# Feed-forward stage: second-half token sums moved from the Vector engine to GpSimd, one token split per unit, and earlier loads for the tail of the down projection

A Trainium2 kernel in raw Bass, reviewed for correctness before it was run.

## The reference

~~~python
import math
import jax, jax.numpy as jnp
from jax import lax
import numpy as np
D_MODEL = 1024
BATCH = 1
SEQ = 2048
DEPTH = 1
DEC_BATCH = 8
DEC_SEQ = 8
PAST_LEN = 1024
PAGE_SIZE = 128
D_MIX = D_MODEL
H_M = 5
HD_M = 128
D_M = H_M * HD_M
H_A = 6
HD_A = 64
D_A = H_A * HD_A
CONV_W = 4
MLSTM_CHUNK = 64
DILATED_PATTERNS = ((128, 1), (512, 4), (2048, 16))
MAX_WINDOW = 2048
D_FF = ((8 * D_MODEL + 767) // 768) * 256
N_IN = 4 * D_M + 2 * H_M + 3 * D_A
EPS = 1e-6
kernel_name = "hymba_mlstm_dilated_swa_decoder_step"
def rms_norm(x, g):
    xf = x.astype(jnp.float32)
    y = xf * lax.rsqrt(jnp.mean(xf * xf, axis=-1, keepdims=True) + EPS)
    return (y * g.astype(jnp.float32)).astype(x.dtype)
def alibi_slopes():
    return 2.0 ** (-8.0 * jnp.arange(1, H_A + 1, dtype=jnp.float32) / H_A)
def causal_conv(u, buf, w):
    T = u.shape[1]
    cat = jnp.concatenate([buf.astype(u.dtype), u], axis=1)
    out = sum(cat[:, i:i + T] * w[i] for i in range(CONV_W))
    return out, cat[:, T:]
def mlstm_chunkwise(q, k, v, ig, lf, C0, n0, m0):
    B, T, H, D = q.shape
    lc = math.gcd(T, MLSTM_CHUNK)
    nc = T // lc
    f32 = jnp.float32
    def chunks(a):
        a = a.astype(f32)
        return jnp.swapaxes(a.reshape((B, nc, lc) + a.shape[2:]), 0, 1)
    causal = jnp.tril(jnp.ones((lc, lc), dtype=bool))
    def step(carry, inp):
        C, n, m = carry
        qc, kc, vc, ic, fc = inp
        b = jnp.swapaxes(jnp.cumsum(fc, axis=1), 1, 2)
        ih = jnp.swapaxes(ic, 1, 2)
        dlog = jnp.where(causal, b[..., :, None] - b[..., None, :] + ih[..., None, :], -jnp.inf)
        inter = b + m[..., None]
        mt = jnp.maximum(inter, jnp.max(dlog, axis=-1))
        s = jnp.einsum('bthd,bshd->bhts', qc, kc) * jnp.exp(dlog - mt[..., None])
        e_inter = jnp.exp(inter - mt)
        num = jnp.einsum('bhts,bshd->bhtd', s, vc) + e_inter[..., None] * jnp.einsum('bhvk,bthk->bhtv', C, qc)
        den = jnp.sum(s, axis=-1) + e_inter * jnp.einsum('bhk,bthk->bht', n, qc)
        h = num / jnp.maximum(jnp.abs(den), jnp.exp(-mt))[..., None]
        b_last = b[..., -1]
        wlog = b_last[..., None] - b + ih
        m_new = jnp.maximum(b_last + m, jnp.max(wlog, axis=-1))
        w = jnp.exp(wlog - m_new[..., None])
        decay = jnp.exp(b_last + m - m_new)
        C_new = decay[..., None, None] * C + jnp.einsum('bhs,bshv,bshk->bhvk', w, vc, kc)
        n_new = decay[..., None] * n + jnp.einsum('bhs,bshk->bhk', w, kc)
        return (C_new, n_new, m_new), jnp.swapaxes(h, 1, 2)
    init = (C0.astype(f32), n0.astype(f32), m0.astype(f32))
    (C, n, m), hs = lax.scan(step, init, (chunks(q), chunks(k), chunks(v), chunks(ig), chunks(lf)))
    h = jnp.swapaxes(hs, 0, 1).reshape(B, T, H, D)
    return h, C, n, m
def combine_patterns(outs, lses):
    w = jax.nn.softmax(jnp.stack(lses, axis=0), axis=0)
    return jnp.sum(w[..., None] * jnp.stack(outs, axis=0), axis=0)
def dilated_attention_prompt(q, k, v, slopes):
    B, S, H, D = q.shape
    f32 = jnp.float32
    scale = HD_A ** -0.5
    outs, lses = [], []
    for win, dil in DILATED_PATTERNS:
        nw = win // dil
        L = S // dil
        nb = -(-L // nw)
        lp = nb * nw
        def to_blocks(a):
            a = jnp.transpose(a.reshape(B, L, dil, H, D), (0, 2, 1, 3, 4))
            a = jnp.pad(a, ((0, 0), (0, 0), (0, lp - L), (0, 0), (0, 0)))
            return a.reshape(B, dil, nb, nw, H, D)
        qb, kb, vb = to_blocks(q), to_blocks(k), to_blocks(v)
        pad_prev = ((0, 0), (0, 0), (1, 0), (0, 0), (0, 0), (0, 0))
        kc = jnp.concatenate([jnp.pad(kb, pad_prev)[:, :, :-1], kb], axis=3)
        vc = jnp.concatenate([jnp.pad(vb, pad_prev)[:, :, :-1], vb], axis=3)
        qi = jnp.arange(nw)[:, None]
        ki = jnp.arange(2 * nw)[None, :]
        dist = qi + nw - ki
        band = (dist >= 0) & (dist <= nw)
        valid = band[None] & ((jnp.arange(nb)[:, None, None] > 0) | (ki[None] >= nw))
        bias = -slopes[:, None, None] * (dist * dil).astype(f32)[None]
        s = jnp.einsum('brnqhd,brnkhd->brnhqk', qb, kc).astype(f32) * scale + bias
        s = jnp.where(valid[:, None], s, -jnp.inf)
        mx = jnp.max(s, axis=-1, keepdims=True)
        p = jnp.exp(s - mx)
        den = jnp.sum(p, axis=-1)
        o = jnp.einsum('brnhqk,brnkhd->brnqhd', p, vc.astype(f32)) / jnp.moveaxis(den, 3, 4)[..., None]
        lse = jnp.moveaxis(mx[..., 0] + jnp.log(den), 3, 4)
        o = jnp.transpose(o.reshape(B, dil, lp, H, D)[:, :, :L], (0, 2, 1, 3, 4)).reshape(B, S, H, D)
        lse = jnp.transpose(lse.reshape(B, dil, lp, H)[:, :, :L], (0, 2, 1, 3)).reshape(B, S, H)
        outs.append(o)
        lses.append(lse)
    return combine_patterns(outs, lses)
def dilated_attention_sample(q, k_all, v_all, slopes):
    B, T, H, D = q.shape
    f32 = jnp.float32
    scale = HD_A ** -0.5
    wb = k_all.shape[1] - T
    outs, lses = [], []
    for win, dil in DILATED_PATTERNS:
        nw = win // dil
        j = jnp.arange(nw + 1)
        idx = wb + jnp.arange(T)[:, None] - j[None, :] * dil
        valid = idx >= 0
        idx = jnp.maximum(idx, 0)
        kg = k_all[:, idx]
        vg = v_all[:, idx]
        bias = -slopes[:, None, None] * (j * dil).astype(f32)[None, None, :]
        s = jnp.einsum('bthd,btjhd->bhtj', q, kg).astype(f32) * scale + bias
        s = jnp.where(valid, s, -jnp.inf)
        mx = jnp.max(s, axis=-1, keepdims=True)
        p = jnp.exp(s - mx)
        den = jnp.sum(p, axis=-1)
        o = jnp.einsum('bhtj,btjhd->bthd', p, vg.astype(f32)) / jnp.swapaxes(den, 1, 2)[..., None]
        lse = jnp.swapaxes(mx[..., 0] + jnp.log(den), 1, 2)
        outs.append(o)
        lses.append(lse)
    return combine_patterns(outs, lses)
def hybrid_layer(x, params, conv_buf, C0, n0, m0, kv_past):
    (g_mix_pre, g_mix_post, g_ffn_pre, g_ffn_post, w_in, b_gates, w_conv, g_mh,
     w_out, w_gate, w_up, w_down) = params
    B, T, _ = x.shape
    f32 = jnp.float32
    a = rms_norm(x, g_mix_pre)
    z = a @ w_in
    cuts = [2 * D_M, 3 * D_M, 4 * D_M, 4 * D_M + 2 * H_M,
            4 * D_M + 2 * H_M + D_A, 4 * D_M + 2 * H_M + 2 * D_A]
    qk_pre, v_m, o_m, gates, q_a, k_a, v_a = jnp.split(z, cuts, axis=-1)
    qk, new_conv = causal_conv(qk_pre, conv_buf, w_conv)
    qk = jax.nn.silu(qk)
    q_m = qk[..., :D_M].reshape(B, T, H_M, HD_M)
    k_m = qk[..., D_M:].reshape(B, T, H_M, HD_M) * (HD_M ** -0.5)
    gates = gates.astype(f32) + b_gates.astype(f32)
    h_m, C, n, m = mlstm_chunkwise(q_m, k_m, v_m.reshape(B, T, H_M, HD_M),
                                   gates[..., :H_M], jax.nn.log_sigmoid(gates[..., H_M:]),
                                   C0, n0, m0)
    h_m = rms_norm(h_m.astype(x.dtype), g_mh.reshape(H_M, HD_M)).reshape(B, T, D_M)
    h_m = jax.nn.sigmoid(o_m) * h_m
    q_a = q_a.reshape(B, T, H_A, HD_A)
    k_a = k_a.reshape(B, T, H_A, HD_A)
    v_a = v_a.reshape(B, T, H_A, HD_A)
    slopes = alibi_slopes()
    if kv_past is None:
        h_a = dilated_attention_prompt(q_a, k_a, v_a, slopes)
        kv_new = jnp.stack([k_a, v_a], axis=2)[:, T - min(MAX_WINDOW, T):]
    else:
        k_all = jnp.concatenate([kv_past[:, :, 0].astype(k_a.dtype), k_a], axis=1)
        v_all = jnp.concatenate([kv_past[:, :, 1].astype(v_a.dtype), v_a], axis=1)
        h_a = dilated_attention_sample(q_a, k_all, v_all, slopes)
        kv_new = jnp.stack([k_a, v_a], axis=2)
    mix = jnp.concatenate([h_m, h_a.astype(x.dtype).reshape(B, T, D_A)], axis=-1) @ w_out
    x = x + rms_norm(mix, g_mix_post)
    hf = rms_norm(x, g_ffn_pre)
    f = (jax.nn.silu(hf @ w_gate) * (hf @ w_up)) @ w_down
    x = x + rms_norm(f, g_ffn_post)
    return x, kv_new, C, n, m, new_conv
def setup_inputs(seed: int = 0) -> dict:
    key = jax.random.key(seed)
    ks = jax.random.split(key, 24)
    f32 = jnp.float32
    wb = min(MAX_WINDOW, PAST_LEN)
    def nrm(k, shape, s=1.0):
        return s * jax.random.normal(k, shape, f32)
    return {
        "x_prompt": nrm(ks[0], (BATCH, SEQ, D_MODEL)),
        "x_sample": nrm(ks[1], (DEC_BATCH, DEC_SEQ, D_MODEL)),
        "cache_kv": nrm(ks[2], (DEPTH, DEC_BATCH, wb, 2, H_A, HD_A)),
        "state_C": nrm(ks[3], (DEPTH, DEC_BATCH, H_M, HD_M, HD_M), 0.05),
        "state_n": nrm(ks[4], (DEPTH, DEC_BATCH, H_M, HD_M), 0.1),
        "state_m": nrm(ks[5], (DEPTH, DEC_BATCH, H_M), 0.5),
        "state_conv": nrm(ks[6], (DEPTH, DEC_BATCH, CONV_W - 1, 2 * D_M)),
        "g_mix_pre": 1.0 + nrm(ks[7], (DEPTH, D_MODEL), 0.02),
        "g_mix_post": 1.0 + nrm(ks[8], (DEPTH, D_MODEL), 0.02),
        "g_ffn_pre": 1.0 + nrm(ks[9], (DEPTH, D_MODEL), 0.02),
        "g_ffn_post": 1.0 + nrm(ks[10], (DEPTH, D_MODEL), 0.02),
        "w_in": nrm(ks[11], (DEPTH, D_MODEL, N_IN), D_MODEL ** -0.5),
        "b_gates": jnp.concatenate(
            [nrm(ks[12], (DEPTH, H_M), 0.1),
             jnp.linspace(3.0, 6.0, H_M, dtype=f32)[None] + nrm(ks[13], (DEPTH, H_M), 0.1)], axis=-1),
        "w_conv": nrm(ks[14], (DEPTH, CONV_W, 2 * D_M), CONV_W ** -0.5),
        "g_mh": 1.0 + nrm(ks[15], (DEPTH, D_M), 0.02),
        "w_out": nrm(ks[16], (DEPTH, D_MIX, D_MODEL), D_MIX ** -0.5),
        "w_gate": nrm(ks[17], (DEPTH, D_MODEL, D_FF), D_MODEL ** -0.5),
        "w_up": nrm(ks[18], (DEPTH, D_MODEL, D_FF), D_MODEL ** -0.5),
        "w_down": nrm(ks[19], (DEPTH, D_FF, D_MODEL), D_FF ** -0.5),
    }
def reference(x_prompt, x_sample, cache_kv, state_C, state_n, state_m, state_conv,
              g_mix_pre, g_mix_post, g_ffn_pre, g_ffn_post, w_in, b_gates, w_conv, g_mh,
              w_out, w_gate, w_up, w_down):
    f32 = jnp.float32
    B = x_prompt.shape[0]
    hp, hs = x_prompt, x_sample
    kv_p, C_p, n_p, m_p, cv_p = [], [], [], [], []
    kv_s, C_s, n_s, m_s, cv_s = [], [], [], [], []
    for l in range(DEPTH):
        params = (g_mix_pre[l], g_mix_post[l], g_ffn_pre[l], g_ffn_post[l], w_in[l], b_gates[l],
                  w_conv[l], g_mh[l], w_out[l], w_gate[l], w_up[l], w_down[l])
        hp, kv, C, n, m, cv = hybrid_layer(
            hp, params,
            jnp.zeros((B, CONV_W - 1, 2 * D_M), hp.dtype),
            jnp.zeros((B, H_M, HD_M, HD_M), f32),
            jnp.zeros((B, H_M, HD_M), f32),
            jnp.zeros((B, H_M), f32),
            None)
        kv_p.append(kv); C_p.append(C); n_p.append(n); m_p.append(m); cv_p.append(cv)
        hs, kv, C, n, m, cv = hybrid_layer(
            hs, params, state_conv[l], state_C[l], state_n[l], state_m[l], cache_kv[l])
        kv_s.append(kv); C_s.append(C); n_s.append(n); m_s.append(m); cv_s.append(cv)
    return (hp, hs,
            jnp.stack(kv_p), jnp.stack(kv_s),
            jnp.stack(C_p), jnp.stack(n_p), jnp.stack(m_p), jnp.stack(cv_p),
            jnp.stack(C_s), jnp.stack(n_s), jnp.stack(m_s), jnp.stack(cv_s))
_drawn_inputs = setup_inputs
def setup_inputs(seed=0):
    import zlib
    import numpy as np
    out = dict(_drawn_inputs(seed))
    spreads = {}
    factors = {'g_mix_post': 3.604, 'g_ffn_pre': 3.429, 'g_ffn_post': 5.047, 'g_mh': 3.737}
    for name, (base, spread) in spreads.items():
        noise = np.random.default_rng([zlib.crc32(name.encode()), seed]).standard_normal(out[name].shape)
        drawn = base * np.exp(spread * noise) if base else spread * noise
        out[name] = __import__('jax').numpy.asarray(drawn.astype(out[name].dtype))
    for name, factor in factors.items():
        out[name] = (out[name] * factor).astype(out[name].dtype)
    return out
~~~

## The kernel before

This version passed the check below.

Parts that the change does not touch are left out, as marked.

~~~python
from contextlib import ExitStack
import concourse.bass as bass
from concourse import mybir
F32 = mybir.dt.float32
BF16 = mybir.dt.bfloat16
ALU = mybir.AluOpType
ACT = mybir.ActivationFunctionType
ds = bass.ds
P = 128
D_MODEL = 1024
SEQ = 2048
DEC_BATCH = 8
DEC_SEQ = 8
PAST_LEN = 1024
H_M, HD_M = 5, 128
H_A, HD_A = 6, 64
D_M = H_M * HD_M
D_A = H_A * HD_A
CONV_W = 4
HIST = CONV_W - 1
D_FF = ((8 * D_MODEL + 767) // 768) * 256
EPS = 1e-6
NSAMP = DEC_BATCH * DEC_SEQ
NTOK = SEQ + NSAMP
TILES = SEQ // P
SAMPLE_TILE = TILES
KT = D_MODEL // P
CHUNK = 512
CHUNKS = [(c * CHUNK, CHUNK) for c in range(SEQ // CHUNK)] + [(SEQ, NSAMP)]
NC = len(CHUNKS)
COL_Q, COL_K, COL_V, COL_O = 0, D_M, 2 * D_M, 3 * D_M
COL_GATES = 4 * D_M
COL_QA = COL_GATES + 2 * H_M
COL_KA = COL_QA + D_A
PAIRS = H_A // 2
F_GATE_ROW = 32
GATE_ROWS = F_GATE_ROW + H_M
SOFT_ROW = 64
SEGMENTS = TILES + DEC_BATCH
FAR = PAST_LEN - 512
FAR_STRIDE = 16
FAR_TILES = FAR * DEC_SEQ // FAR_STRIDE // P
NEAR_TILES = (PAST_LEN - FAR) // P
CACHE_TILES = FAR_TILES + NEAR_TILES
KEYS = CACHE_TILES * P + DEC_SEQ
HT = H_A * DEC_SEQ
Q_ROWS = 2 * DEC_SEQ
ROW_TILE = 32
Q_TILES = (H_A // 2 - 1) * ROW_TILE + Q_ROWS
OWN_Q = H_A // 2 * DEC_BATCH * Q_ROWS
CONSTANTS = ("ident", "attn_bias", "sample_bias", "causal", "sample_causal", "member", "carries", "own_head")
# ... lines 52 to 61 left out
class Sems:
    def __init__(self, nc):
        self._nc, self._taken = nc, []
    def new(self, *names):
        made = [self._nc.alloc_semaphore(name=n) for n in names]
        self._taken += made
        return made
    def give_back(self, *kept):
        self._nc.clear_and_free_semaphores([s for s in self._taken if not any(s is k for k in kept)])
        self._nc.all_engine_barrier()
        self._taken = list(kept)
# ... lines 73 to 92 left out
DILATIONS = (1, 4, 16)
BAND = (2 * P, 2 * P, P)
BAND_AT = (0, 2 * P, 4 * P)
BAND_COLS = 5 * P
ROW = HD_A + 2
VROW = 2 * 2 * (HD_A + 1)
# ... lines 99 to 111 left out
CLASSES = DILATIONS[2]
RUN = (P // CLASSES, P * DILATIONS[1] // CLASSES, P)
# ... lines 114 to 131 left out
def stage_inputs_and_prompt_attention(nc, g, sems):
    X_SLOTS = 4
    N_GATES = 2 * H_M
    GATES_AT = 2 * D_A
# ... lines 136 to 144 left out
    V_STORES = 1 + RUN[0]
    Q_LAG = 2
    LAST_CHUNK_UNIT = next(u for u in range(per_pair) if units[u][3][-1][1] * P >= CHUNKS[NC - 2][0])
    PT, PROBS, STAGES, AHEAD, TURNED, LOWS, SORTS = 3, 3, 3, 4, 3, 8, 8
    SOFT_AT = (13, 14, 15)
    SOFT_PARTS = (slice(0, 12 * P), slice(12 * P, NTOK))
    stores_before = lambda slot, step: (step - slot + STAGES - 1) // STAGES
    with ExitStack() as ctx:
        sb = lambda n, s, d=F32, to=ctx: to.enter_context(nc.sbuf_tensor(n, s, d))
        pb = lambda n, w=CHUNK, to=ctx: to.enter_context(nc.psum_tensor(n, [P, w], F32))
# ... lines 155 to 244 left out
        V_LEFT = D_A // 2
# ... lines 246 to 823 left out
TAB_LOG, TAB_SIZE = 0, 4
TAB_DECAY = (TILES + 1) * TAB_SIZE
TAB_CONV = TAB_DECAY + SEGMENTS
TAB_GAIN = TAB_CONV + 2 * CONV_W
TAB_HIST = TAB_GAIN + 1
TAB_N = TAB_HIST + 2 * DEC_BATCH * HIST
TAB = TAB_N + DEC_BATCH
K_SCALE = HD_M ** -0.5
ROW_W, ROW_E, ROW_M = 32, 64, 96
def stage_sample_and_gates(nc, g, sems):
    NEW = CACHE_TILES * P
    BIG = CHUNK // P
    with ExitStack() as ctx:
        sb = lambda n, s, d=F32: ctx.enter_context(nc.sbuf_tensor(n, s, d))
        pb = lambda n, s: ctx.enter_context(nc.psum_tensor(n, s, F32))
# ... lines 839 to 870 left out
        O_FIRST = 5
        O_GROUPS = ((ps_o, 0, O_FIRST), (ps_s[0], O_FIRST, DEC_BATCH))
# ... lines 873 to 885 left out
        TOK_BANKS = [ps_big[0], ps_big[1], ps_small[1], ps_big[0], ps_big[1]]
        groups = [list(range(t, t + 4)) for t in range(0, TILES, 4)] + [[TILES]]
        EARLY_GROUPS = 3
# ... lines 889 to 896 left out
        with nc.Block() as block:
# ... lines 898 to 1111 left out
            def _(dve):
# ... lines 1113 to 1150 left out
                def log_forget():
                    dve.wait_ge(g.soft_done, 7)
                    dve.wait_ge(f_copied, 1)
                    nc.vector.scalar_tensor_tensor(lf[:, :], fgate[:, :], 0.0, soft[:, :], ALU.min, ALU.subtract).then_inc(lf_done, 1)
                def running_maximum():
                    dve.wait_ge(lf_done, 1)
# ... lines 1157 to 1257 left out
def stage_mlstm(nc, g, sems):
    n_units, n_steps = 2 * NC, TILES
    n_all = TILES + 1
    V_SLOTS = 3
    heads = range(H_M)
    with ExitStack() as ctx:
        sb = lambda n, s, d=F32: ctx.enter_context(nc.sbuf_tensor(n, s, d))
        pb = lambda n, s: ctx.enter_context(nc.psum_tensor(n, s, F32))
# ... lines 1266 to 1334 left out
        SAMPLE_COL = TILES * TAB_SIZE
# ... lines 1336 to 1342 left out
        with nc.Block() as block:
# ... lines 1344 to 1792 left out
            def _(dve):
# ... lines 1794 to 1798 left out
                def split(h, i, quarters=range(4)):
                    for quarter in quarters:
                        part = slice(quarter * KT // 4, (quarter + 1) * KT // 4)
                        dve.wait_ge(w_hi_done, (h * 4 + i) * 4 + quarter + 1)
                        nc.vector.tensor_tensor(w_lo[:, part, i, :], w_raw[i % 2][:, part, :], w_hi[:, part, i, :],
                                                ALU.subtract).then_inc(w_split, 1)
# ... lines 1805 to 2046 left out
HIDDEN_TILES = D_FF // P
PAIR = 2 * CHUNK
N_PAIRS = SEQ // PAIR
PAIR_TILES = PAIR // P
HK = KT // 2
PRODUCTS = 7
A11, S1, S2, A12, S3, S4, A22 = range(PRODUCTS)
B11, T1, T2, B21, T3, B22, T4 = range(PRODUCTS)
W_ORDER = [A11, A22, S1, S2, A12, S3, S4]
X_S1, X_S2, X_SD = range(PRODUCTS, PRODUCTS + 3)
SUM_ORDER = [[T1, T3, T2, T4, X_SD], [T1, T3, T2, T4]]
T_ORDER = [[B11, B21, T1, T2, T3, X_S1, X_S2, X_SD, B22, T4], [B11, T1, T3, B21, T2, T4, B22]]
HOME_AFTER = {T1: (0, B22), T3: (1, T1), B21: (0, T4), T2: (1, T3), T4: (1, T2), B22: (1, T4)}
SOLO = 8
UNIT = ([(m, 0) for m in range(SOLO)] + [(m + d, q) for m in range(SOLO, HIDDEN_TILES, 2) for d in range(2) for q in range(N_PAIRS)]
        + [(m, 1) for m in range(SOLO)])
UNITS = len(UNIT)
FIRST_Q1 = UNIT.index((SOLO, 1))
LAST_Q0 = UNIT.index((HIDDEN_TILES - 1, 0))
SETS = list(range(HIDDEN_TILES)) + list(range(SOLO))
N_SETS = len(SETS)
USERS = ([[n] for n in range(SOLO)] + [[n, n + 1] for n in range(SOLO, UNITS - SOLO, 2)] + [[n] for n in range(UNITS - SOLO, UNITS)])
SET_OF = [k for k, users in enumerate(USERS) for _ in users]
SLOTS = 4
T_STEPS = {1: [(0, B11), (1, T1)], 2: [(0, T1), (1, T3)], 3: [(0, T3), (0, B21)], 4: [(1, T2), (0, T2)], 5: [(1, T4), (0, T4)], 6: [(0, B22)]}
T_IN_UNIT = {n: [j for summed, j in steps if not summed] for n, steps in T_STEPS.items()}
H_A11, H_S2, H_S3, H_A22, H_S1, H_S4, H_A12 = range(PRODUCTS)
DOWN_BLOCK = list(range(PRODUCTS))
SUMMED = (H_S1, H_S2, H_S3, H_S4)
EVEN_HIGH, ODD_HIGH = [[H_A11], [H_S3], []], [[H_A22, H_A12], [H_S1, H_S2], [H_S4]]
DOWN_SUMS = ["T1", "T2", "T3", "T4"]
DOWN_FROM = [(0, 0), "T2", "T3", "T4", "T1", (1, 1), (1, 0)]
SAMPLED = {0: 0, 4: 0, 5: 1, 6: 1}
AWAY_DONE = 4
D_PAIRS = HIDDEN_TILES // 2
N_PAIRS_Y = TILES // 2
SAMPLE_FINAL = N_PAIRS_Y + 2
TAIL, TAIL_PIECES = 4, 3
# ... lines 2085 to 2090 left out
FREE_AFTER = {n: free_after(n) for n in range(SLOTS, UNITS)}
def in_four(tile):
    return tile.rearrange("p (k c) -> p k c", k=HK)
def t_at(q, j):
    return (len(T_ORDER[0]) if q else 0) + T_ORDER[q].index(j) + 1
def sum_at(q, j):
    return (len(SUM_ORDER[0]) if q else 0) + SUM_ORDER[q].index(j) + 1
def quarter(x, q, lower, second):
    first = q * PAIR + second * CHUNK
    return x[:, HK:KT, first:first + CHUNK] if lower else x[:, 0:HK, first:first + CHUNK]
def stage_mix_out(nc, g, sems):
    HALVES = D_MODEL // CHUNK
    PAT = len(DILATIONS)
    AHEAD = 2
    STEPS = 9
    with ExitStack() as ctx:
        sb = lambda n, s, d=F32: ctx.enter_context(nc.sbuf_tensor(n, s, d))
# ... lines 2108 to 2121 left out
        ps_y = [g.mix_y[0], ctx.enter_context(nc.psum_tensor("o_ps_y1", [P, D_MODEL], F32))]
        turned = [ctx.enter_context(nc.psum_tensor(f"o_turned{i}", [P, KT, P], F32)) for i in range(2)]
# ... lines 2124 to 2143 left out
        SPLIT_IN_STEP = {4: B11, 5: B21, 9: T1, 12: T2, 15: T3}
        SUM_IN_STEP = {8: T1, 10: T3, 11: T2, 13: T4}
        with nc.Block() as block:
# ... lines 2147 to 2233 left out
            def _(act):
# ... lines 2235 to 2248 left out
                def split_tokens(j):
                    if j in SUM_ORDER[0]:
                        act.wait_ge(g.t_sums, sum_at(0, j))
                    nc.scalar.activation(g.t_hi[j], t_from[j], ACT.Copy).then_inc(g.t_high, 1)
                def keep_turned(t, s, n):
                    act.wait_ge(turned_ready, t + 1)
                    nc.scalar.activation(g.x32[:, :, ds(t * P, n)], turned[s][:, :, 0:n], ACT.Copy).then_inc(turned_free, 1)
                def step(t, s, n, nth, first, more):
                    act.wait_ge(y_ready, t + 1)
# ... lines 2258 to 2290 left out
            def _(dve):
# ... lines 2292 to 2294 left out
                def compare(t, s, nth):
                    low = by_pattern(s)[:, :, :, HD_A + 1]
                    dve.wait_ge(comb_in[s], (nth + 1) * 16)
                    nc.vector.tensor_tensor(c_min[:, :], low[:, 0, :], low[:, 1, :], ALU.min).then_inc(c_step, 1)
                    dve.wait_ge(c_step, t * STEPS + 1)
                    nc.vector.tensor_tensor(c_min[:, :], c_min[:, :], low[:, 2, :], ALU.min).then_inc(c_step, 1)
                    dve.wait_ge(c_step, t * STEPS + 2)
                    nc.vector.tensor_tensor(c_diff[s][:, :, :], c_min[:, :].unsqueeze(1).to_broadcast([P, PAT, H_A]), low,
# ... lines 2303 to 2343 left out
                def sum_tokens(j):
                    x11, x12 = quarter(g.x32, 0, False, False), quarter(g.x32, 0, False, True)
                    x21, x22 = quarter(g.x32, 0, True, False), quarter(g.x32, 0, True, True)
                    if j == T1:
                        dve.wait_ge(turned_free, PAIR_TILES + 2)
                        dve.wait_ge(g.t_low, t_at(0, B11))
                        into, one, other = x11, x12, x11
                    elif j == T3:
                        dve.wait_ge(g.t_sums, sum_at(0, T1))
                        into, one, other = x12, x22, x12
                    elif j == T2:
                        dve.wait_ge(g.t_low, t_at(0, T1))
                        into, one, other = x11, x22, x11
                    else:
                        dve.wait_ge(g.t_sums, sum_at(0, T2))
                        dve.wait_ge(g.t_low, t_at(0, B21))
                        into, one, other = x21, x21, x11
                    nc.vector.tensor_tensor(into, one, other, ALU.subtract).then_inc(g.t_sums, 1)
                def split_tokens(j):
                    dve.wait_ge(g.t_high, t_at(0, j))
                    nc.vector.tensor_tensor(g.t_lo[j], t_from[j], g.t_hi[j], ALU.subtract).then_inc(g.t_low, 1)
                def step(t, s, n, nth, first, more):
                    dve.wait_ge(rstd_y_done, t + 1)
# ... lines 2367 to 2387 left out
def stage_ffn(nc, g, sems):
    HALVES = D_MODEL // CHUNK
    NEAR, AWAY, SAMPLE = range(3)
# ... lines 2391 to 2397 left out
    N_FINAL = TILES + 1
    BANKS, RAWS, H_SLOTS = 6, 4, 3
    with ExitStack() as ctx:
        sb = lambda n, s, d=F32: ctx.enter_context(nc.sbuf_tensor(n, s, d))
# ... lines 2402 to 2418 left out
        HOMES = {B11: (0, False, False), T1: (0, True, True), T3: (0, False, True), B21: (0, True, False),
# ... lines 2420 to 2455 left out
        pb = lambda n, w: ctx.enter_context(nc.psum_tensor(n, [P, w], F32))
# ... lines 2457 to 2471 left out
        gate_in, up_in, store = g.f_gate_in, g.f_up_in, [store0, store1]
        t_high, t_low, t_sums = g.t_high, g.t_low, g.t_sums
        upper, lower = slice(0, HK), slice(HK, KT)
        gate1, gate2, up1, up2 = raw_gate[:, upper, :], raw_gate[:, lower, :], raw_up[:, upper, :], raw_up[:, lower, :]
# ... lines 2476 to 2478 left out
        in_halves = lambda tile: tile.rearrange("p (r c) -> p r c", r=2)
        def t_from(q, j):
            x11, x12 = quarter(g.x32, q, False, False), quarter(g.x32, q, False, True)
            x21, x22 = quarter(g.x32, q, True, False), quarter(g.x32, q, True, True)
            return {B11: x11, T2: x11, B21: x21, T4: x21, B22: x22, T3: x12, T1: t_sum, X_S1: g.x32[:, upper, s_cols],
                    X_S2: g.x32[:, lower, s_cols], X_SD: s_diff}[j]
        def h_parts(b, part):
            return h_block[b].rearrange("p (r i) c -> p r i c", i=2)[:, :, part, :]
# ... lines 2487 to 2489 left out
            e = partner(n) % SLOTS if UNIT[n][0] % 2 else n % SLOTS
            return {H_A11: near[e], H_S3: h_diff[:, :], H_A22: away[n % SLOTS], H_A12: near[n % SLOTS], H_S1: away[e], H_S2: near[e],
                    H_S4: near[n % SLOTS]}[b]
        def h_sums_at(n, b):
            return sum(3 if UNIT[i][0] % 2 else 1 for i in range(n)) + 1 + {H_S3: 0, H_S1: 0, H_S2: 1, H_S4: 2}[b]
        def h_at(n, b):
            return sum(len(blocks_of(i)) for i in range(n)) + blocks_of(n).index(b) + 1
        def stores_of(b, n):
            return sum(b in blocks_of(i) for i in range(n))
        def y_tile(p, second_rows, half):
            t = p // 4 * PAIR_TILES + p % 4 + (PAIR_TILES // 2 if second_rows else 0)
            return g.x32[:, half * HK:(half + 1) * HK, t * P:(t + 1) * P]
        def at_y(jn, p):
            return jn * N_PAIRS_Y + p + sum(s < jn for s in SAMPLED) + (jn in SAMPLED and p > 0)
        def at_sample(jn):
            return at_y(jn, 0) + 1
        LAST_Y = at_y(PRODUCTS - 1, N_PAIRS_Y - 1)
        def kept_at(e):
            if e == at_sample(0):
                return d_kept, 1
            return (a_kept, e + (e < at_sample(0))) if e <= at_y(0, N_PAIRS_Y - 1) else (d_kept, e - N_PAIRS_Y + 1)
        def final_tile(f):
            if f == SAMPLE_FINAL:
                return g.x32[:, :, s_cols], NSAMP, SAMPLE_TILE
            p = f % N_PAIRS_Y if f < SAMPLE_FINAL else f - 1 - N_PAIRS_Y
            t = p // 4 * PAIR_TILES + p % 4 + (PAIR_TILES // 2 if f < N_PAIRS_Y else 0)
            return g.x32[:, :, t * P:(t + 1) * P], P, t
        def final_rows(f):
            tile, n, _ = final_tile(f)
            return in_k(y_s) if n == NSAMP else tile
        with nc.Block() as block:
            @block.sync
            def _(sp):
# ... lines 2523 to 2530 left out
                def store_hidden(n):
                    m, q = UNIT[n]
                    cols = slice(m // 2 * 2 * P, (m // 2 + 1) * 2 * P)
                    for b in blocks_of(n):
                        sp.wait_ge(h_low, h_at(n, b))
                        sp.dma_start(g.h_dram[b, q, :, :, cols], h_block[b]).then_inc(h_store[b], 16)
                def load_hidden(x):
                    jn, q, half = x // 4, x % 4 // 2, x % 2
                    b, s = DOWN_BLOCK[jn], x % H_SLOTS
                    if x < H_SLOTS - 1:
                        sp.wait_ge(p_done, made(LAST_Q0, A22))
                    elif x == H_SLOTS - 1:
                        sp.wait_ge(h_low, h_at(UNITS - 1, blocks_of(UNITS - 1)[-1]))
                    else:
                        before = x - H_SLOTS
                        sp.wait_ge(y_ready, at_y(before // 4, before % 4 * 2 + 1) + 1)
                    sp.wait_ge(h_store[b], 16 * stores_of(b, UNITS if q else LAST_Q0 + 1))
                    for part, to in enumerate((slot_hi[s], slot_lo[s])):
                        sp.dma_start(to, g.h_dram[b, q, :, half * 2 + part, :]).then_inc(h_in[s], 16)
                def load_down(r):
                    jn, i = divmod(r, D_PAIRS)
                    if r == 0:
                        sp.wait_ge(p_done, made(LAST_Q0, A22))
                    if r >= RAWS:
                        sp.wait_ge(d_low, r - RAWS + 1)
                    if r == D_PAIRS:
                        sp.wait_ge(down_store, D_PAIRS * 4 * 16)
                    src = DOWN_FROM[jn]
                    if src in DOWN_SUMS:
# ... lines 2560 to 2567 left out
                for n in range(UNITS):
                    if n:
                        store_hidden(n - 1)
                    k = SET_OF[n]
                    if n == USERS[k][-1] and n and k + 2 < N_SETS:
                        load_up(k + 2)
                        load_gate(k + 2)
                    if n == 0:
                        load_up(2)
                        load_gate(2)
                    if n == UNITS - TAIL:
                        load_hidden(0)
                        load_hidden(1)
                    if n >= UNITS - TAIL:
                        for i in range((n - UNITS + TAIL) * TAIL_PIECES, min((n - UNITS + TAIL + 1) * TAIL_PIECES, D_PAIRS)):
                            load_down(i)
                store_hidden(UNITS - 1)
                for jn in range(PRODUCTS):
                    for quart in range(4):
                        if jn * 4 + quart + 2 < PRODUCTS * 4:
                            load_hidden(jn * 4 + quart + 2)
                        if jn + 1 < PRODUCTS:
                            for i in range(quart * 3, min(quart * 3 + 3, D_PAIRS)):
                                load_down((jn + 1) * D_PAIRS + i)
                sp.wait_ge(store[0], (N_FINAL + 1) // 2 * 16)
                sp.wait_ge(store[1], N_FINAL // 2 * 16)
            @block.tensor
            def _(pe):
                def multiply(n, j, bank, first):
                    q, k = UNIT[n][1], SET_OF[n]
                    pe.wait_ge(w_low, w_at(k, j))
                    if n in (0, FIRST_Q1):
                        pe.wait_ge(t_low, t_at(q, j))
                    for kt in range(HK):
                        high, low = w_hi[j][k % 2][:, kt, :], w_lo[j][k % 2][:, kt, :]
# ... lines 2603 to 2611 left out
                def sample(n):
                    k = SET_OF[n]
                    pe.wait_ge(w_low, w_at(k, A12))
                    if n == 0:
                        pe.wait_ge(t_low, t_at(0, X_SD))
                    else:
                        pe.wait_ge(hidden_done, row_at(max(i for i in range(n) if UNIT[i][1] == 0), SAMPLE))
# ... lines 2619 to 2622 left out
                def unit(n):
# ... lines 2624 to 2634 left out
                    pe.wait_ge(kept, 3 * n + 1)
                    multiply(n, S2, one, False).then_inc(p_done, 1)
                    multiply(n, A12, bank2[v], True).then_inc(p_done, 1)
                    pe.wait_ge(kept, 3 * n + 3)
                    multiply(n, S3, one, False).then_inc(p_done, 1)
                    multiply(n, S4, bank3[v], False).then_inc(p_done, 1)
                    pe.wait_ge(combined, 3 * n + 2)
                    multiply(n, A22, one, False).then_inc(p_done, 1)
                def bank_free(e):
                    if e >= BANKS:
                        pe.wait_ge(*kept_at(e - BANKS))
                    elif e >= 2:
                        pe.wait_ge(hidden_done, row_at(UNITS - 1, NEAR))
                    else:
                        pe.wait_ge(hidden_done, row_at(LAST_Q0, SAMPLE))
                def down_pair(jn, p):
# ... lines 2651 to 2655 left out
                    for i in range(D_PAIRS):
                        if p == 0:
                            pe.wait_ge(d_low, jn * D_PAIRS + i + 1)
                        toks = slice(i * 2 * P + p % 2 * P, i * 2 * P + (p % 2 + 1) * P)
                        mm = product(nc.tensor, bank[:, :], slot_hi[s][:, toks], slot_lo[s][:, toks], d_hi[jn % 2][:, i, :],
# ... lines 2661 to 2690 left out
            def _(act):
                def w_split(k, j):
# ... lines 2693 to 2699 left out
                    nc.scalar.activation(w_hi[j][k % 2], w_from[j], ACT.Copy).then_inc(w_high, 1)
                def t_split(q, j):
                    if j in SUM_ORDER[q]:
                        act.wait_ge(t_sums, sum_at(q, j))
                    if q and j in HOME_AFTER:
                        act.wait_ge(t_low, t_at(*HOME_AFTER[j]))
                    nc.scalar.activation(t_hi[q][j], t_from(q, j), ACT.Copy).then_inc(t_high, 1)
                def keep_high(n, b):
                    if b in SUMMED:
# ... lines 2709 to 2717 left out
                def unit(n):
# ... lines 2719 to 2747 left out
                    if n == 0:
                        t_split(0, T4)
                    for j in T_IN_UNIT.get(n, ()):
                        t_split(1, j)
                    if q == 0:
                        act.wait_ge(hidden_done, row_at(n, SAMPLE))
                        nc.scalar.activation(hs_hi[:, UNIT[n][0], :], s_gate, ACT.Copy).then_inc(hs_high, 1)
                    act.wait_ge(combined, 3 * n + 1)
                    nc.scalar.activation(near[n % SLOTS], near[n % SLOTS], ACT.Silu).then_inc(silu_done, 1)
                    if fresh:
                        w_split(k + 1, A12)
                        w_split(k + 1, S3)
                    act.wait_ge(combined, 3 * n + 3)
                    nc.scalar.activation(away[n % SLOTS], away[n % SLOTS], ACT.Silu).then_inc(silu_done, 1)
                    if fresh:
                        w_split(k + 1, S4)
                    if n >= UNITS - TAIL:
                        for i in range((n - UNITS + TAIL) * TAIL_PIECES, min((n - UNITS + TAIL + 1) * TAIL_PIECES, D_PAIRS)):
                            down_high(i)
                def down_high(r):
                    jn, i = divmod(r, D_PAIRS)
                    act.wait_ge(d_in[r % RAWS], 16 * (r // RAWS + 1))
                    if i == 0 and jn >= 2:
                        act.wait_ge(y_ready, at_y(jn - 2, N_PAIRS_Y - 1) + 1)
                    elif i == 0 and jn == 1:
                        act.wait_ge(p_done, UNITS * PRODUCTS)
                    nc.scalar.activation(d_hi[jn % 2][:, i, :], raw_piece[r % RAWS], ACT.Copy).then_inc(d_high, 1)
                def square(f):
# ... lines 2776 to 2788 left out
                for j in (X_S1, X_S2, X_SD):
                    t_split(0, j)
                t_split(0, B22)
                w_split(0, S3)
                w_split(0, S4)
                for n in range(UNITS):
                    unit(n)
                for part in range(3):
                    hidden_high(UNITS - 1, part)
                act.wait_ge(down_store, D_PAIRS * 4 * 16)
                for jn in range(PRODUCTS):
                    for p in range(N_PAIRS_Y):
# ... lines 2801 to 2803 left out
                        if jn + 1 < PRODUCTS:
                            for i in range(2 * p, min(2 * p + 2, D_PAIRS)):
                                down_high((jn + 1) * D_PAIRS + i)
                        if jn == AWAY_DONE:
                            square(p)
                        if jn == PRODUCTS - 1:
                            square(N_PAIRS_Y + p + (N_PAIRS_Y + p >= SAMPLE_FINAL))
                            if p == 1:
                                square(SAMPLE_FINAL)
            @block.gpsimd
            def _(pool):
                nc.gpsimd.memset(power[:, :], -0.5).then_inc(rstd_step, 1)
                pool.wait_ge(rstd_step, 1)
                def sum_down(i):
                    b11, b12, b21, b22 = [raw_down[:, x, :] for x in range(4)]
                    if i:
                        pool.wait_ge(down_store, 16 * 4 * i)
                    else:
                        pool.wait_ge(t_low, t_at(1, B22))
                    for a in range(2):
                        m = 2 * i + a
                        pool.dma_start(raw_down[:, 2 * a:2 * a + 2, :], g.w_down[m * P:(m + 1) * P, :].rearrange("p (h c) -> p h c", h=2))\
                            .then_inc(down_in, 16)
                    pool.wait_ge(down_in, 32 * (i + 1))
                    nc.gpsimd.tensor_tensor(down_sum[:, :], b12, b11, ALU.subtract).then_inc(down_step, 1)
                    pool.wait_ge(down_step, 4 * i + 1)
                    pool.dma_start(g.down_sums[DOWN_SUMS.index("T1"), i, :, :], down_sum[:, :]).then_inc(down_store, 16)
                    nc.gpsimd.tensor_tensor(b12, b22, b12, ALU.subtract).then_inc(down_step, 1)
                    pool.wait_ge(down_step, 4 * i + 2)
                    pool.dma_start(g.down_sums[DOWN_SUMS.index("T3"), i, :, :], b12).then_inc(down_store, 16)
                    nc.gpsimd.tensor_tensor(b22, b22, down_sum[:, :], ALU.subtract).then_inc(down_step, 1)
                    pool.wait_ge(down_step, 4 * i + 3)
                    pool.dma_start(g.down_sums[DOWN_SUMS.index("T2"), i, :, :], b22).then_inc(down_store, 16)
                    nc.gpsimd.tensor_tensor(b21, b22, b21, ALU.subtract).then_inc(down_step, 1)
                    pool.wait_ge(down_step, 4 * i + 4)
                    pool.dma_start(g.down_sums[DOWN_SUMS.index("T4"), i, :, :], b21).then_inc(down_store, 16)
                def inverse_rms(f):
                    s, n = f % 2, final_tile(f)[1]
                    pool.wait_ge(ss_done, f + 1)
                    if f >= 2:
                        pool.wait_ge(y_done, f - 1)
                    nc.gpsimd.tensor_scalar(ms[s][0:n, :], ss[s][0:n, :], 1.0 / D_MODEL, EPS, ALU.mult, ALU.add).then_inc(rstd_step, 1)
                    pool.wait_ge(rstd_step, 2 + 2 * f)
                    nc.gpsimd.tensor_tensor(rstd[s][0:n, :], ms[s][0:n, :], power[0:n, :], ALU.pow).then_inc(rstd_step, 1)
                def add_to_residual(f):
                    _, n, t = final_tile(f)
                    pool.wait_ge(y_done, f + 1)
                    dst = g.y_prompt[t * P:(t + 1) * P, :] if n == P else g.y_sample
                    pool.dma_start(dst, y_homes[f % 2][0:n, :], accum_op=ALU.add).then_inc(store[f % 2], 16)
                for i in range(D_PAIRS):
                    pool.wait_ge(p_done, made(SOLO + 2 * i, A11))
                    sum_down(i)
                for f in range(N_FINAL):
                    inverse_rms(f)
                    if f:
                        add_to_residual(f - 1)
                add_to_residual(N_FINAL - 1)
            @block.vector
            def _(dve):
# ... lines 2863 to 2865 left out
                def sum_weights(k, j):
                    if j == S1:
                        dve.wait_ge(up_in, 16 * (k + 1))
                        dve.wait_ge(gate_in, 16 * (k + 1))
                        one, other, how = up1, up2, ALU.add
                    elif j == S2:
                        dve.wait_ge(w_sums, 4 * k + 1)
                        one, other, how = w_sum[S1], gate1, ALU.subtract
                    elif j == S3:
                        one, other, how = gate1, up1, ALU.subtract
                    else:
                        dve.wait_ge(w_sums, 4 * k + 2)
                        one, other, how = gate2, w_sum[S2], ALU.subtract
                    nc.vector.tensor_tensor(w_sum[j], one, other, how).then_inc(w_sums, 1)
                def w_sum_up(k):
                    for j in (S1, S2, S3, S4):
                        sum_weights(k, j)
                def t_split(q, j):
                    dve.wait_ge(t_high, t_at(q, j))
                    nc.vector.tensor_tensor(t_lo[q][j], t_from(q, j), t_hi[q][j], ALU.subtract).then_inc(t_low, 1)
                def sample_difference():
                    nc.vector.tensor_tensor(s_diff, g.x32[:, lower, s_cols], g.x32[:, upper, s_cols],
                                            ALU.subtract).then_inc(t_sums, 1)
                def t_sum_up(j):
                    x11, x12 = quarter(g.x32, 1, False, False), quarter(g.x32, 1, False, True)
                    x21, x22 = quarter(g.x32, 1, True, False), quarter(g.x32, 1, True, True)
                    if j == T1:
                        one, other, how = x12, x11, ALU.subtract
                    elif j == T3:
                        dve.wait_ge(t_sums, sum_at(1, T1))
                        one, other, how = x22, x12, ALU.subtract
                    elif j == T2:
                        dve.wait_ge(t_sums, sum_at(1, T3))
                        dve.wait_ge(t_low, t_at(1, B11))
                        one, other, how = x12, x11, ALU.add
                    else:
                        dve.wait_ge(t_sums, sum_at(1, T2))
                        dve.wait_ge(t_low, t_at(1, B21))
                        one, other, how = x21, x11, ALU.subtract
                    nc.vector.tensor_tensor(t_from(1, j), one, other, how).then_inc(t_sums, 1)
                def keep_low(n, b):
                    dve.wait_ge(h_high, h_at(n, b))
                    nc.vector.tensor_tensor(h_parts(b, 1), in_halves(h_from(n, b)), h_parts(b, 0), ALU.subtract).then_inc(h_low, 1)
                def sum_hidden(n, b):
                    if b == H_S3:
                        s = n % SLOTS
                        dve.wait_ge(hidden_done, row_at(n, NEAR))
                        nc.vector.tensor_tensor(h_diff[:, :], near[s], away[s], ALU.subtract).then_inc(h_sums, 1)
                        return
                    e, o = partner(n) % SLOTS, n % SLOTS
                    if b == H_S1:
                        dve.wait_ge(hidden_done, row_at(n, NEAR))
                        nc.vector.tensor_tensor(away[e], away[e], away[o], ALU.add).then_inc(h_sums, 1)
                    elif b == H_S2:
                        dve.wait_ge(h_sums, h_sums_at(n, H_S1))
                        nc.vector.tensor_tensor(near[e], away[e], near[e], ALU.subtract).then_inc(h_sums, 1)
# ... lines 2922 to 2969 left out
                def unit(n):
# ... lines 2971 to 2973 left out
                    if n == USERS[k][0] and k + 1 < N_SETS:
                        w_sum_up(k + 1)
                    if fresh:
                        w_split(k + 1, A11)
                        w_split(k + 1, A22)
                        w_split(k + 1, S1)
                        w_split(k + 1, S2)
                    if q == 0:
                        sample_hidden(n)
                    for step in T_STEPS.get(n, ()):
                        if step[0]:
                            t_sum_up(step[1])
                        else:
                            t_split(1, step[1])
                    combine_near(n)
                    if q == 0:
                        sample_low(n)
                    if fresh:
                        w_split(k + 1, A12)
                    combine_mid(n)
                    if fresh:
                        w_split(k + 1, S3)
                    combine_away(n)
                    if fresh:
                        w_split(k + 1, S4)
                    hide_away(n)
                    hide_near(n)
                    if n >= UNITS - TAIL:
                        for i in range((n - UNITS + TAIL) * TAIL_PIECES, min((n - UNITS + TAIL + 1) * TAIL_PIECES, D_PAIRS)):
                            down_low(i)
                def first_unit():
                    sum_weights(0, S1)
                    w_split(0, A11)
                    sum_weights(0, S2)
                    sum_weights(0, S3)
                    w_split(0, A22)
                    w_split(0, S1)
                    sum_weights(0, S4)
# ... lines 3012 to 3014 left out
                    for j in (X_S1, X_S2, X_SD):
                        t_split(0, j)
                    w_split(0, S3)
                    w_split(0, S4)
                    t_split(0, B22)
                    w_sum_up(1)
                    sample_hidden(0)
                    combine_near(0)
                    sample_low(0)
                    t_split(0, T4)
                    combine_mid(0)
                    w_split(1, A11)
# ... lines 3027 to 3035 left out
                def down_low(r):
                    jn, i = divmod(r, D_PAIRS)
                    dve.wait_ge(d_high, r + 1)
                    nc.vector.tensor_tensor(d_lo[jn % 2][:, i, :], raw_piece[r % RAWS], d_hi[jn % 2][:, i, :], ALU.subtract).then_inc(d_low, 1)
# ... lines 3040 to 3110 left out
N_IN = 4 * D_M + 2 * H_M + 3 * D_A
# ... lines 3112 to 3171 left out
def build(nc, dram):
    with ExitStack() as ctx:
        sems = Sems(nc)
        g = Program(dram)
        internal = lambda name, shape, d=F32: nc.dram_tensor(name, shape, d, kind="Internal").ap()
# ... lines 3177 to 3182 left out
        sb = lambda scope, n, s, d=F32: scope.enter_context(nc.sbuf_tensor(n, s, d))
# ... lines 3184 to 3190 left out
        with ExitStack() as kept, ExitStack() as mix:
            g.table = sb(kept, "table", [P, H_M, TAB])
            g.a_vb = g.m_w_raw0[:, :, :].rearrange("p k c -> p (k c)").bitcast(BF16)
            g.m_w_in0 = nc.alloc_semaphore(name="m_w_in0")
# ... lines 3195 to 3224 left out
            g.mix_y = [mix.enter_context(nc.psum_tensor(f"m_ps_then_y{i}", [P, D_MODEL], F32)) for i in range(1)]
# ... lines 3226 to 3245 left out
def kernel(**inputs):
# ... lines 3247 to 3251 left out
    for name, shape in views().items():
        arrays[f"in_{name}"] = np.ascontiguousarray(inputs[name]).reshape(shape)
        dram[name] = nc.dram_tensor(f"in_{name}", shape, F32, kind="ExternalInput").ap()
    for name, table in shape_constants().items():
        arrays[f"const_{name}"] = np.ascontiguousarray(table, dtype=np.float32)
        dram[name] = nc.dram_tensor(f"const_{name}", table.shape, F32, kind="ExternalInput").ap()
    for name, shape in output_shapes().items():
        dram[name] = nc.dram_tensor(f"out_{name}", shape, F32, kind="ExternalOutput").ap()
# ... lines 3260 to 3265 left out
~~~

## The change

The four Strassen-style token sums of the second prompt half (T1, T3, T2, T4) move from the Vector engine to GpSimd, which is idle until the down-weight sums begin. The high and low splits of that half are spread one per unit over units 1 to 7, and the Vector half of each split runs after `combine_away`. The first down-projection pieces are requested one unit before they are consumed, and the first two hidden-block loads move behind them to the last two units. `tail_pieces` gives all three engines the same piece ranges.

~~~diff
--- before.py
+++ after.py
@@ -2067,10 +2067,9 @@
 N_SETS = len(SETS)
 USERS = ([[n] for n in range(SOLO)] + [[n, n + 1] for n in range(SOLO, UNITS - SOLO, 2)] + [[n] for n in range(UNITS - SOLO, UNITS)])
 SET_OF = [k for k, users in enumerate(USERS) for _ in users]
 SLOTS = 4
-T_STEPS = {1: [(0, B11), (1, T1)], 2: [(0, T1), (1, T3)], 3: [(0, T3), (0, B21)], 4: [(1, T2), (0, T2)], 5: [(1, T4), (0, T4)], 6: [(0, B22)]}
-T_IN_UNIT = {n: [j for summed, j in steps if not summed] for n, steps in T_STEPS.items()}
+T_IN_UNIT = {n: [j] for n, j in enumerate(T_ORDER[1], 1)}
 H_A11, H_S2, H_S3, H_A22, H_S1, H_S4, H_A12 = range(PRODUCTS)
 DOWN_BLOCK = list(range(PRODUCTS))
 SUMMED = (H_S1, H_S2, H_S3, H_S4)
 EVEN_HIGH, ODD_HIGH = [[H_A11], [H_S3], []], [[H_A22, H_A12], [H_S1, H_S2], [H_S4]]
@@ -2495,8 +2494,11 @@
         def h_at(n, b):
             return sum(len(blocks_of(i)) for i in range(n)) + blocks_of(n).index(b) + 1
         def stores_of(b, n):
             return sum(b in blocks_of(i) for i in range(n))
+        def tail_pieces(n):
+            first = (n - UNITS + TAIL) * TAIL_PIECES
+            return min(first, D_PAIRS), min(first + TAIL_PIECES, D_PAIRS)
         def y_tile(p, second_rows, half):
             t = p // 4 * PAIR_TILES + p % 4 + (PAIR_TILES // 2 if second_rows else 0)
             return g.x32[:, half * HK:(half + 1) * HK, t * P:(t + 1) * P]
         def at_y(jn, p):
@@ -2574,14 +2576,13 @@
                         load_gate(k + 2)
                     if n == 0:
                         load_up(2)
                         load_gate(2)
-                    if n == UNITS - TAIL:
-                        load_hidden(0)
-                        load_hidden(1)
-                    if n >= UNITS - TAIL:
-                        for i in range((n - UNITS + TAIL) * TAIL_PIECES, min((n - UNITS + TAIL + 1) * TAIL_PIECES, D_PAIRS)):
+                    if n >= UNITS - TAIL - 1:
+                        for i in range(*tail_pieces(n + 1)):
                             load_down(i)
+                    if n >= UNITS - 2:
+                        load_hidden(n - UNITS + 2)
                 store_hidden(UNITS - 1)
                 for jn in range(PRODUCTS):
                     for quart in range(4):
                         if jn * 4 + quart + 2 < PRODUCTS * 4:
@@ -2761,9 +2762,9 @@
                     nc.scalar.activation(away[n % SLOTS], away[n % SLOTS], ACT.Silu).then_inc(silu_done, 1)
                     if fresh:
                         w_split(k + 1, S4)
                     if n >= UNITS - TAIL:
-                        for i in range((n - UNITS + TAIL) * TAIL_PIECES, min((n - UNITS + TAIL + 1) * TAIL_PIECES, D_PAIRS)):
+                        for i in range(*tail_pieces(n)):
                             down_high(i)
                 def down_high(r):
                     jn, i = divmod(r, D_PAIRS)
                     act.wait_ge(d_in[r % RAWS], 16 * (r // RAWS + 1))
@@ -2813,8 +2814,26 @@
             @block.gpsimd
             def _(pool):
                 nc.gpsimd.memset(power[:, :], -0.5).then_inc(rstd_step, 1)
                 pool.wait_ge(rstd_step, 1)
+                def t_sum_up(j):
+                    x11, x12 = quarter(g.x32, 1, False, False), quarter(g.x32, 1, False, True)
+                    x21, x22 = quarter(g.x32, 1, True, False), quarter(g.x32, 1, True, True)
+                    if j == T1:
+                        pool.wait_ge(t_low, t_at(0, T3))
+                        one, other, how = x12, x11, ALU.subtract
+                    elif j == T3:
+                        pool.wait_ge(t_sums, sum_at(1, T1))
+                        one, other, how = x22, x12, ALU.subtract
+                    elif j == T2:
+                        pool.wait_ge(t_sums, sum_at(1, T3))
+                        pool.wait_ge(t_low, t_at(1, B11))
+                        one, other, how = x12, x11, ALU.add
+                    else:
+                        pool.wait_ge(t_sums, sum_at(1, T2))
+                        pool.wait_ge(t_low, t_at(1, B21))
+                        one, other, how = x21, x11, ALU.subtract
+                    nc.gpsimd.tensor_tensor(t_from(1, j), one, other, how).then_inc(t_sums, 1)
                 def sum_down(i):
                     b11, b12, b21, b22 = [raw_down[:, x, :] for x in range(4)]
                     if i:
                         pool.wait_ge(down_store, 16 * 4 * i)
@@ -2849,8 +2868,10 @@
                     _, n, t = final_tile(f)
                     pool.wait_ge(y_done, f + 1)
                     dst = g.y_prompt[t * P:(t + 1) * P, :] if n == P else g.y_sample
                     pool.dma_start(dst, y_homes[f % 2][0:n, :], accum_op=ALU.add).then_inc(store[f % 2], 16)
+                for j in SUM_ORDER[1]:
+                    t_sum_up(j)
                 for i in range(D_PAIRS):
                     pool.wait_ge(p_done, made(SOLO + 2 * i, A11))
                     sum_down(i)
                 for f in range(N_FINAL):
@@ -2885,25 +2906,8 @@
                     nc.vector.tensor_tensor(t_lo[q][j], t_from(q, j), t_hi[q][j], ALU.subtract).then_inc(t_low, 1)
                 def sample_difference():
                     nc.vector.tensor_tensor(s_diff, g.x32[:, lower, s_cols], g.x32[:, upper, s_cols],
                                             ALU.subtract).then_inc(t_sums, 1)
-                def t_sum_up(j):
-                    x11, x12 = quarter(g.x32, 1, False, False), quarter(g.x32, 1, False, True)
-                    x21, x22 = quarter(g.x32, 1, True, False), quarter(g.x32, 1, True, True)
-                    if j == T1:
-                        one, other, how = x12, x11, ALU.subtract
-                    elif j == T3:
-                        dve.wait_ge(t_sums, sum_at(1, T1))
-                        one, other, how = x22, x12, ALU.subtract
-                    elif j == T2:
-                        dve.wait_ge(t_sums, sum_at(1, T3))
-                        dve.wait_ge(t_low, t_at(1, B11))
-                        one, other, how = x12, x11, ALU.add
-                    else:
-                        dve.wait_ge(t_sums, sum_at(1, T2))
-                        dve.wait_ge(t_low, t_at(1, B21))
-                        one, other, how = x21, x11, ALU.subtract
-                    nc.vector.tensor_tensor(t_from(1, j), one, other, how).then_inc(t_sums, 1)
                 def keep_low(n, b):
                     dve.wait_ge(h_high, h_at(n, b))
                     nc.vector.tensor_tensor(h_parts(b, 1), in_halves(h_from(n, b)), h_parts(b, 0), ALU.subtract).then_inc(h_low, 1)
                 def sum_hidden(n, b):
@@ -2979,13 +2983,8 @@
                         w_split(k + 1, S1)
                         w_split(k + 1, S2)
                     if q == 0:
                         sample_hidden(n)
-                    for step in T_STEPS.get(n, ()):
-                        if step[0]:
-                            t_sum_up(step[1])
-                        else:
-                            t_split(1, step[1])
                     combine_near(n)
                     if q == 0:
                         sample_low(n)
                     if fresh:
@@ -2993,14 +2992,16 @@
                     combine_mid(n)
                     if fresh:
                         w_split(k + 1, S3)
                     combine_away(n)
+                    for j in T_IN_UNIT.get(n, ()):
+                        t_split(1, j)
                     if fresh:
                         w_split(k + 1, S4)
                     hide_away(n)
                     hide_near(n)
                     if n >= UNITS - TAIL:
-                        for i in range((n - UNITS + TAIL) * TAIL_PIECES, min((n - UNITS + TAIL + 1) * TAIL_PIECES, D_PAIRS)):
+                        for i in range(*tail_pieces(n)):
                             down_low(i)
                 def first_unit():
                     sum_weights(0, S1)
                     w_split(0, A11)
~~~

## The check

The check is the build for the chip, then a run in the instruction-level simulator with its race detector on. The run must end, and the outputs must be finite and agree with the reference within bounds. The ways it can end:

A. it passes
B. a data race: two accesses to the same memory (SBUF, PSUM or DRAM) that nothing orders, a PSUM bank conflict among them
C. a semaphore race: a wait that different increments can meet, or an increment or clear that is not ordered with a wait and can change what the wait sees
D. deadlock or hang: instructions wait on each other for ever, whether the build finds the cycle, the simulator stops, or the run times out
E. NaN or inf turns up in an output or on the way
F. wrong values: finite, but they differ from the reference by more than the check allows
G. a read of memory that was never written or still holds another tile's data, or an access out of bounds
H. the build refuses the kernel: no space, an operand or instruction that the hardware rules do not allow, or a check of the builder such as low-precision accumulation
I. the chip stops the program with an error

## The review, before the run

**Split schedule.** `T_ORDER[1]` is B11, T1, T3, B21, T2, T4, B22, so `T_IN_UNIT` places them in units 1 to 7.
- `FIRST_Q1` is 9, so PE's `t_low` waits for the second half come after the last split.
- ACT's `HOME_AFTER` waits always point to an earlier split: T3 in unit 3 needs (1,T1) from unit 2, T2 in unit 5 needs (1,T3) from unit 3, T4 in unit 6 needs (1,T2) from unit 5, and B22 in unit 7 needs (1,T4) from unit 6.
- GpSimd's T2 needs B11 split (unit 1), and its T4 needs B21 split (unit 4). There is no cycle.

**Data hazards of the moved sums.**
- T3 overwrites x12 after T1 has read it, behind `sum_at(1, T1)`.
- T2 overwrites x11 only after B11's `t_low`, and T4 overwrites x21 only after B21's.
- T1 goes to `t_sum`. `HOME_AFTER[T3] = (1, T1)` suggests this is the first half's x12 quarter; `pool.wait_ge(t_low, t_at(0, T3))` covers its previous reader.
- Reads of second-half `g.x32` rely on the stage boundary, as `sample_difference` seems to.
- The operands are SBUF fp32, which GpSimd handles. `t_from`, `sum_at` and `t_at` are in scope.

**Tail.** UNITS = 44 and D_PAIRS = 11.
- `tail_pieces(40..44)` gives 0–2, 3–5, 6–8, 9–10 and an empty range. SP issues them at n = 39 to 42, and ACT and DVE consume them at 40 to 43.
- With RAWS = 4, SP at n = 40 blocks until `d_low` reaches 2 (unit 40), at n = 41 until 5 (unit 41), and at n = 42 until 7 (unit 42). Pieces are always loaded before the unit that needs them.
- Weight sets 28 and 29 are requested before the blocking `load_down` calls of n = 40 and 41. Set 29 is first needed in unit 42, so nothing deadlocks.
- The first load keeps its wait for `made(LAST_Q0, A22)`, unit 34.
- `load_hidden(0)` and `load_hidden(1)` keep their waits and only move later.

**Semaphore `t_sums`, the least trusted place.** It is a counter whose values have meaning by position.
- `SUM_ORDER[0] = [T1, T3, T2, T4, X_SD]`. `stage_mix_out` makes the first four increments, so the feed-forward stage starts at 4.
- DVE's `sample_difference` should be the fifth, and the second-half T1 the sixth (`sum_at(1, T1)` = 6).
- Before the change both came from DVE, so program order fixed which was fifth. Now GpSimd makes T1's increment while DVE makes the one for X_SD.
- GpSimd's only gate on T1 is `t_low >= t_at(0, T3)`, which is 5. `SPLIT_IN_STEP` has `15: T3`, so `t_low` is already 5 when the mix stage ends. The wait says nothing about X_SD, whose own `t_low` value is 8.
- GpSimd's opening memset and `rstd_step` wait involve no other engine.

T1 can therefore raise `t_sums` from 4 to 5 before `sample_difference` has run. ACT's `t_split(0, X_SD)` runs `act.wait_ge(t_sums, sum_at(0, X_SD))`, a wait for 5, and either increment can meet it. If T1 meets it, ACT copies `s_diff` before DVE has written it.

This is likely in practice as well. DVE's `first_unit` starts with weight sums that wait for `up_in` and `gate_in`, while T1 may start almost at once. Even if the call to `sample_difference` stands first on DVE, no edge orders the two increments. Waiting on `t_sums >= sum_at(0, X_SD)` before T1, or using a separate semaphore for GpSimd's sums, would close this; neither is present.

The later waits for 6 to 9 come out right in either order, so this does not hang. A stale `s_diff` read could also surface as a data race or an unwritten read, but the ambiguous wait is the more direct finding.

**Numerics.** The same subtractions and additions run in fp32, so nothing else should move.

Chances: A 7%, B 9%, C 76%, D 2%, E 1%, F 2%, G 2%, H 1%, I 0%.

Forecast: C

## The result

The version failed with a semaphore race.

~~~text
SemaphoreRace: Activation (I-32331) waits for semaphore $112 f_t_sums >= 5, which can be met by Pool (I-34275) (incremented it to 5) and also by DVE (I-34604) (incremented it to 6): on hardware the wait may pass after either.
~~~

## The repair

A later version passed the same check. Against the failing version:

~~~diff
--- before.py
+++ after.py
@@ -2813,19 +2813,19 @@
                                 square(SAMPLE_FINAL)
             @block.gpsimd
             def _(pool):
                 nc.gpsimd.memset(power[:, :], -0.5).then_inc(rstd_step, 1)
                 pool.wait_ge(rstd_step, 1)
                 def t_sum_up(j):
                     x11, x12 = quarter(g.x32, 1, False, False), quarter(g.x32, 1, False, True)
                     x21, x22 = quarter(g.x32, 1, True, False), quarter(g.x32, 1, True, True)
                     if j == T1:
-                        pool.wait_ge(t_low, t_at(0, T3))
+                        pool.wait_ge(t_low, t_at(0, X_SD))
                         one, other, how = x12, x11, ALU.subtract
                     elif j == T3:
                         pool.wait_ge(t_sums, sum_at(1, T1))
                         one, other, how = x22, x12, ALU.subtract
                     elif j == T2:
                         pool.wait_ge(t_sums, sum_at(1, T3))
                         pool.wait_ge(t_low, t_at(1, B11))
                         one, other, how = x12, x11, ALU.add
                     else:
~~~

## Why

**The counter.** `f_t_sums` is a counter whose waits identify a sum by its place. `SUM_ORDER = [[T1, T3, T2, T4, X_SD], [T1, T3, T2, T4]]` and `sum_at` give X_SD of the first half the value 5 and T1 of the second half the value 6.

`sum_tokens` in `stage_mix_out` makes the first four increments. The fifth is meant to come from `sample_difference` on the Vector engine and the sixth from the second-half `t_sum_up(T1)`.

**What the change broke.** Before, both increments came from the Vector engine, so its program order decided which was fifth. The change moved `t_sum_up` to GpSimd. Apart from GpSimd's wait on its own memset, its only gate on T1 is

`pool.wait_ge(t_low, t_at(0, T3))`

T3 is at index 4 of `T_ORDER[0]`, so the wait is for 5. The mix stage makes five `t_low` increments, one for each entry of `SPLIT_IN_STEP` (B11, B21, T1, T2, T3). The gate is therefore met before X_SD's difference need exist.

**Order of events.**
1. The mix stage leaves `f_t_sums` at 4 and `t_low` at 5.
2. GpSimd passes its gate, computes T1 and raises `f_t_sums` to 5.
3. The Vector engine runs `sample_difference` and raises it to 6.
4. The Scalar engine's `t_split(0, X_SD)` has `act.wait_ge(t_sums, sum_at(0, X_SD))`, a wait for 5. Either increment can meet it.

These are the numbers in the message: a wait of `>= 5`, Pool "incremented it to 5", DVE "incremented it to 6". The message does not name the source lines. That the waiting instruction is X_SD's split follows from `sum_at(0, X_SD)` being the value 5.

**The repair.** One line changes: `pool.wait_ge(t_low, t_at(0, X_SD))`. X_SD is at index 7, so the wait is for 8. The shown increments of `t_low` all come from the Vector engine, and the eighth belongs to X_SD's low split.
- That split does `dve.wait_ge(t_high, t_at(q, j))`, so it follows the Scalar engine's copy of `s_diff`.
- The copy follows the wait for `f_t_sums >= 5`.

GpSimd's T1 increment now comes after that wait has passed, so only `sample_difference` can make the value 5. This is a cure, because a real chain of waits orders the two increments. It also still covers the old bound, since 8 is above 5.

The printed code shows no cycle: the Scalar and Vector engines issue X_SD's splits before their unit 2, where a split first needs one of GpSimd's sums. The passing run agrees.

**Unconnected lines.** `tail_pieces`, the moved `load_hidden` and `load_down` calls, `T_IN_UNIT` and the later place of `t_split(1, j)` are all kept unchanged by the repair. The waits for 6 to 9 need both increments in either order, since GpSimd's T3 itself waits for 6.

**Not settled.** The call site of `sample_difference` is in lines left out, so how much later it runs than GpSimd's T1 cannot be read; the message shows only that T1 came first in the simulation. What values the failing version would have produced is not run. A wait on `t_sums >= sum_at(0, X_SD)` before T1 should also order the increments, but is not run.

## On a chip

It would do harm on a chip if T1 got there first: the Scalar engine could copy `s_diff` into `t_hi` before or while the Vector engine writes it. The Trainium skill's "Trainium Architecture — The Big Picture" says that engines run in parallel and synchronize only through semaphores, and the printed lines show no other wait that would hold the copy back. How large the error would be is not shown: `t_lo` is computed as `s_diff` minus that same `t_hi`, which could hide part of a finite stale value but not a NaN.

## The review in hindsight

The review named the fault and its letter. The deciding step was to count `t_sums` as a sequence with owners: four increments from the mix stage, X_SD fifth, T1 sixth, and then to observe that the fifth and sixth now came from different engines. It then evaluated GpSimd's gate, `t_at(0, T3)` = 5, against X_SD's own `t_low` value of 8, which is the number the repair uses.

The tool's message matches its numbers, including Pool reaching 5 first. The review did not rest its argument on where `sample_difference` is called, which is left out, and said that no edge orders the increments even if it came first on the Vector engine.

Its two proposed fixes differ from the one that passed. One gated T1 on `t_sums` itself and the other gave GpSimd's sums a separate semaphore, while the repair gates on X_SD's `t_low`, which also places T1 after the Scalar engine's wait. Neither proposed form is run.

## What to carry to other kernels

When work moves to another engine, list every semaphore it increments and check whether other engines still increment the same one. A wait that takes a counter's value to mean one particular increment needs the later increments ordered after that one, and program order on one engine stops giving that order once a second engine joins. For each wait on such a counter, ask whether the new engine's increment can arrive early and meet it. Work out the value of the moved code's first gate and check that it comes after the previous position's increment, and preferably after that position's waiter too.
